# A change to a kernel

A Trainium2 kernel in raw Bass. Each change is traced through the code before it is run; then its result is given, and at the end why.

## The inputs

From the reference program:

~~~python
D_MODEL = 1024
BATCH = 1
SEQ = 256
DEPTH = 2
CHUNK = 64
Q_BLOCK = 128
N_A_LAYERS = DEPTH // 2
N_B_LAYERS = DEPTH - N_A_LAYERS
DIFF_HEADS = 8
DIFF_HEAD_DIM = D_MODEL // (2 * DIFF_HEADS)
DIFF_V_DIM = 2 * DIFF_HEAD_DIM
SB_HEADS = 16
SB_HEAD_DIM = D_MODEL // SB_HEADS
PEER_HEADS = 8
PEER_N_KEYS = 128
PEER_N_EXPERTS = PEER_N_KEYS * PEER_N_KEYS
PEER_TOPK = 16
PEER_QUERY_DIM = 128
PEER_HALF = PEER_QUERY_DIM // 2
PEER_TOKEN_BLOCK = 128
ROPE_THETA = 10000.0
LN_EPS = 1e-5
RMS_EPS = 1e-5
DEEPNORM_ALPHA = (2.0 * DEPTH) ** 0.25
DEEPNORM_BETA = (8.0 * DEPTH) ** -0.25
N_A_LAYERS_2 = DEPTH // 2
N_B_LAYERS_2 = DEPTH - N_A_LAYERS_2
D_FF = 2816
RMS_EPS_2 = 1e-6
RWKV_HEAD = 64
RWKV_HEADS = D_MODEL // RWKV_HEAD
DECAY_LORA = 64
AAA_LORA = 64
GATE_LORA = 128
GN_EPS = 64e-5
ATT_HEAD = 64
Q_HEADS = D_MODEL // ATT_HEAD
KV_HEADS = 4
GROUP = Q_HEADS // KV_HEADS
WINDOW = 128
BLOCK = 128
KV_WIDTH = KV_HEADS * ATT_HEAD
MASK_VALUE = -1e30
def setup_inputs(seed=0):
    out = dict(first_inputs(seed))
    for name, value in second_inputs(seed + 1).items():
        if name != "x":
            out[name + "_2"] = value
    return out
def setup_inputs(seed=0):
    import zlib
    import numpy as np
    out = dict(_drawn_inputs(seed))
    spreads = {}
    factors = {'subln_g_a': 2.849, 'rwkv_w1_2': 8.0, 'rwkv_w2_2': 8.0, 'attn_b_q_2': 7.433}
    for name, (base, spread) in spreads.items():
        noise = np.random.default_rng([zlib.crc32(name.encode()), seed]).standard_normal(out[name].shape)
        drawn = base * np.exp(spread * noise) if base else spread * noise
        out[name] = __import__('jax').numpy.asarray(drawn.astype(out[name].dtype))
    for name, factor in factors.items():
        out[name] = (out[name] * factor).astype(out[name].dtype)
    return out
~~~

## The kernel

This version passes the check below. Parts that the changes do not touch are left out, as marked.

~~~python
from contextlib import ExitStack
import math
import numpy as np
import concourse.bass as bass
from concourse import mybir
from concourse.alu_op_type import AluOpType as ALU
ACT = mybir.ActivationFunctionType
AX = mybir.AxisListType.X
F32 = mybir.dt.float32
R32 = mybir.dt.float32r
U32 = mybir.dt.uint32
P = 128
SEQ, D = 256, 1024
TB = SEQ // P
KT = D // P
HALF = 512
# ... lines 17 to 19 left out
HD = 64
DIFF_HEADS, HEADS = 8, 16
LAMBDA_INIT = 0.8 - 0.6 * math.exp(-0.3 * 0)
NKEY, TOPK, PH = 128, 16, 8
D_FF = 2816
FT = D_FF // P
KV_HEADS, GROUP = 4, 4
# ... lines 27 to 83 left out
class Line:
    def __init__(self, sem, engine):
        self.sem, self.engine, self.count, self.seen = sem, engine, 0, {}
    def wait(self, *marks):
        for m in marks:
            if m is None or self.seen.get(id(m.sem), 0) >= m.value:
                continue
            self.seen[id(m.sem)] = m.value
            if self.engine:
                self.engine.wait_ge(m.sem, m.value)
    def last(self):
        return Mark(self.sem, self.count) if self.count else None
    def do(self, make, *after, chain=True):
        self.wait(*after)
        if chain:
            self.wait(self.last())
        self.count += 1
        if self.engine:
            make(self.engine).then_inc(self.sem, 1)
        return self.last()
    def run(self, makes, *after):
        self.wait(*after)
        self.count += 1
        if self.engine:
            for make in makes:
                made = make(self.engine)
            made.then_inc(self.sem, 1)
        return self.last()
    def dma(self, out, in_, sem, value, *after):
        self.wait(*after)
# ... lines 114 to 116 left out
class Ring:
    def __init__(self, slots):
        self.slots, self.free, self.n = slots, [()] * len(slots), 0
    def take(self):
        self.at = self.n % len(self.slots)
        self.n += 1
        return self.slots[self.at], self.free[self.at], self.at
    def give(self, at, *marks):
        self.free[at] = marks
def bcast(ap, axis, n):
    a = ap.unsqueeze(axis)
    shape = list(a.shape)
    shape[axis] = n
    return a.broadcast_to(shape)
class Program:
    RAW, SPLIT = 3, 3
    def __init__(self, nc, dram, out, stages, ctx, placed, which=None, engine=None):
        self.nc, self.dram, self.out, self.ctx, self.placed = nc, dram, out, ctx, placed
# ... lines 135 to 140 left out
        sb = lambda *a: self.sb(ctx, *a)
        self.resid = sb("resid", [P, TB, D], F32)
        self.xt_hi = sb("xt_hi", [P, KT, SEQ], R32)
        self.xt_lo = sb("xt_lo", [P, KT, SEQ], R32)
        self.fixed = sb("fixed", [P, 2 * P], F32)
        self.ident, self.iota = self.fixed[:, 0:P], self.fixed[:, P:2 * P]
        self.chan = sb("chan", [P, N_CH], F32)
        self.raw = [sb(f"w_raw{i}", [P, D], F32) for i in range(self.RAW)]
        self.hi = [sb(f"w_hi{i}", [P, D], R32) for i in range(self.SPLIT)]
        self.lo = [sb(f"w_lo{i}", [P, D], R32) for i in range(self.SPLIT)]
        self.raw_sem = [self.sem(f"w_raw_loaded{i}") for i in range(self.RAW)]
        self.banks = [self.place(ctx, f"bank{i}", lambda: nc.psum_tensor(f"bank{i}", [P, HALF], F32))
                      for i in range(8)]
# ... lines 154 to 157 left out
        self.bank_free = [()] * 8
# ... lines 159 to 164 left out
    def sb(self, ctx, name, shape, dt=F32):
        self.n_names += 1
        name = f"{name}_{self.n_names}"
        return self.place(ctx, name, lambda: self.nc.sbuf_tensor(name, shape, dt))
    def load(self, out, in_, *after):
        self.n_load += 1
        return self.pool.dma(out, in_, self.sem(f"load{self.n_load}"), 16, *after)
# ... lines 172 to 174 left out
    def const(self, ctx, *names):
        got, marks = {}, []
# ... lines 177 to 184 left out
    def join(self):
        lines = (self.pe, self.act, self.dve, self.pool)
        marks = [a.last() for a in lines]
        for a in lines:
            a.wait(*marks)
    def prepare(self):
        n = self.prepared
        self.prepared += 1
        raw, hi, lo = self.raw[n % self.RAW], self.hi[n % self.SPLIT], self.lo[n % self.SPLIT]
# ... lines 194 to 210 left out
    def product_cols(self, name, bank, xh, xl, *after):
        hi, lo, ready = self.piece(name)
        out = self.banks[bank][:, 0:SEQ]
        makes = []
        for k in range(KT):
            wh, wl = hi[:, k * P:(k + 1) * P], lo[:, k * P:(k + 1) * P]
            for w, x in ((wh, xh), (wh, xl), (wl, xh)):
                first, final = not makes, len(makes) == 3 * KT - 1
                makes.append(lambda e, w=w, x=x, k=k, first=first, final=final: e.matmul(
                    out, w, x[:, k, :], start=first, stop=final))
        m = self.pe.run(makes, *ready, *self.bank_free[bank], *after)
        self.used_by(m)
        return m
    def rows_step(self, name, banks, xh, xl, first, final, *after):
        hi, lo, ready = self.piece(name)
        makes = []
        for tb in range(TB):
            sh, sl = xh[:, tb * P:(tb + 1) * P], xl[:, tb * P:(tb + 1) * P]
            for s, w, st, en in ((sh, hi, first, False), (sh, lo, False, False), (sl, hi, False, final)):
                for half in range(2):
                    b = self.banks[banks[tb * 2 + half]]
                    makes.append(lambda e, b=b, s=s, w=w, half=half, st=st, en=en: e.matmul(
                        b[:, :], s, w[:, half * HALF:(half + 1) * HALF], start=st, stop=en))
        free = [m for b in banks for m in self.bank_free[b]] if first else []
        m = self.pe.run(makes, *ready, *free, *after)
        self.used_by(m)
        return m
# ... lines 238 to 241 left out
    def transpose_split(self, src, src_mark, hi, lo, scale=None, tmp=None, dst_free=(), banks=(0, 1, 2, 3)):
        marks = []
        for n in range(KT // 2):
            b = banks[n % len(banks)]
            bank = self.banks[b]
# ... lines 247 to 255 left out
            wide = bank[:, :].rearrange("p (a t) -> p a t", a=2)
# ... lines 257 to 260 left out
            else:
                for i in range(2):
                    sc = scale(2 * n + i)
# ... lines 264 to 276 left out
    def transpose_plain(self, src, src_mark, dst, *after, banks=(4, 5, 6, 7)):
        for n in range(KT // 2):
            b = banks[n % len(banks)]
            bank = self.banks[b]
# ... lines 281 to 292 left out
        return self.transpose_split(self.resid, mark, self.xt_hi, self.xt_lo, dst_free=(self.pe.last(),))
# ... lines 294 to 296 left out
    def layer_norm(self, ctx, y, y_mark, g, b, *row_marks):
        st = self.sb(ctx, f"ln_stats{self.n_load}", [P, TB, 2, 6], F32)
        mv = self.sb(ctx, f"ln_mv{self.n_load}", [P, TB, 2], F32)
        self.dve.wait(y_mark)
        for tb in range(TB):
            for h in range(2):
                m = self.dve.do(lambda e: e.bn_stats(st[:, tb, h, :], y[:, tb, h * HALF:(h + 1) * HALF]))
        for tb in range(TB):
# ... lines 305 to 308 left out
        for tb in range(TB):
            self.dve.do(lambda e: e.tensor_scalar(y[:, tb, :], y[:, tb, :], mv[:, tb, 0:1], mv[:, tb, 1:2],
                                                  ALU.subtract, ALU.mult))
        for tb in range(TB):
            self.dve.do(lambda e: e.tensor_tensor(y[:, tb, :], y[:, tb, :], g[:, :], ALU.mult), *row_marks)
        for tb in range(TB):
# ... lines 315 to 317 left out
        for tb in range(TB):
# ... lines 319 to 322 left out
    def pre_norm(self, ctx, scale, hi, lo, tmp, dst_free=()):
# ... lines 324 to 326 left out
        for tb in range(TB):
            m = self.dve.do(lambda e: e.tensor_scalar(xn[:, tb, :], self.resid[:, tb, :], ss[:, tb:tb + 1], None,
                                                      ALU.mult), m)
        return self.transpose_split(xn, m, hi, lo, scale=scale, tmp=tmp, dst_free=dst_free)
# ... lines 331 to 338 left out
        for tb in range(TB):
# ... lines 340 to 344 left out
    def close_first(self, ctx, y, tag, banks, m):
        g = self.sb(ctx, f"row_g{tag}", [P, D], F32)
        b = self.sb(ctx, f"row_b{tag}", [P, D], F32)
        gm, bm = self.row(f"ln_g{tag}", g[:, :]), self.row(f"ln_b{tag}", b[:, :])
        for tb in range(TB):
            for h in range(2):
                bk = self.banks[banks[tb * 2 + h]]
                m = self.dve.do(lambda e: e.scalar_tensor_tensor(
                    y[:, tb, h * HALF:(h + 1) * HALF], self.resid[:, tb, h * HALF:(h + 1) * HALF], ALPHA,
                    bk[:, :], ALU.mult, ALU.add), m)
                self.bank_free[banks[tb * 2 + h]] = (m,)
        m = self.layer_norm(ctx, y, m, g, b, gm, bm)
        return self.refresh_xt(m)
    def out_rows(self, banks, dst, m, add=None):
        marks = []
        for tb in range(TB):
            for h in range(2):
                bk, d = self.banks[banks[tb * 2 + h]], dst[:, tb, h * HALF:(h + 1) * HALF]
# ... lines 363 to 369 left out
    def start(self):
        x = self.dram["x"].rearrange("(b p) d -> p b d", p=P)
        marks = [self.load(self.resid[:, :, :], x), self.load(self.fixed[:, :], self.dram["fixed"]),
                 self.load(self.chan[:, :], self.dram["chan"])]
        for line in (self.pe, self.act, self.dve, self.pool):
            line.wait(*marks)
        if self.stages[0] in ("diff", "peer0", "stick", "peer1"):
            self.refresh_xt(None)
    def finish(self):
        for tb in range(TB):
            self.pool.wait(self.dve.last())
        m = self.load(self.out.rearrange("(b p) d -> p b d", p=P), self.resid[:, :, :])
        self.pool.wait(m)
    def diff(self):
        with ExitStack() as ctx:
# ... lines 385 to 390 left out
            qt, kt = sb("qt", [P, KT, SEQ]), sb("kt", [P, KT, SEQ])
# ... lines 392 to 401 left out
            marks = []
# ... lines 403 to 420 left out
            a_ring = Ring([sb(f"a{i}", [P, SEQ]) for i in range(3)])
            at_ring = Ring([sb(f"at{i}", [P, SEQ]) for i in range(3)])
            st_ring = Ring([sb(f"st{i}", [P, 8]) for i in range(3)])
            score_bank, turn_bank, out_bank = Ring([0, 1, 2, 3]), Ring([4, 5]), Ring([6, 7])
            for b in range(8):
                self.bank_free[b] = ()
            for tb in range(TB):
                n = (tb + 1) * P
                mask = c["diff_mask"][:, tb * SEQ:tb * SEQ + n]
                for h in range(DIFF_HEADS):
                    s, s_free, s_at = s_ring.take()
                    st, st_free, st_at = st_ring.take()
                    for mp in range(2):
                        bk, b_free, b_at = score_bank.take()
                        bank = self.banks[bk]
                        r = slice(mp * HD, (mp + 1) * HD)
                        pm = self.pe.run([lambda e: e.matmul(bank[:, 0:n], qt[r, h, tb * P:(tb + 1) * P],
                                                             kt[r, h, 0:n], start=True, stop=True)], *b_free)
                        d = self.dve.do(lambda e: e.scalar_tensor_tensor(
                            s[:, mp, 0:n], bank[:, 0:n], scale, mask, ALU.mult, ALU.add), pm, *s_free, *st_free,
                            chain=False)
                        score_bank.give(b_at, d)
                    d = self.dve.do(lambda e: e.tensor_reduce(st[:, 0:2], s[:, :, 0:n], AX, ALU.max, negate=True), d)
                    for mp in range(2):
                        a = self.act.do(lambda e: e.activation(s[:, mp, 0:n], s[:, mp, 0:n], ACT.Exp,
                                                               bias=st[:, mp:mp + 1], accum_out=st[:, 2 + mp:3 + mp]),
                                        d, chain=False)
                    av, a_free, a_at = a_ring.take()
                    self.dve.do(lambda e: e.reciprocal(st[:, 4:6], st[:, 2:4]), a)
# ... lines 450 to 453 left out
                    d = self.dve.do(lambda e: e.scalar_tensor_tensor(av[:, 0:n], s[:, 1, 0:n], st[:, 6:7],
                                                                     av[:, 0:n], ALU.mult, ALU.add))
                    s_ring.give(s_at, d)
                    st_ring.give(st_at, d)
                    self.values(av, d, n, tb, h, a_ring, a_at, at_ring, turn_bank, out_bank,
                                v[:, :, h * P:(h + 1) * P], o)
            self.join()
            ss = sb("ss", [P, TB * DIFF_HEADS])
            ov = o[:, :, :].rearrange("p b (h d) -> p (b h) d", d=P)
            sq = q[:, :, :].rearrange("p b (h d) -> p (b h) d", d=P)
            self.dve.do(lambda e: e.tensor_tensor(sq, ov, ov, ALU.mult))
            self.dve.do(lambda e: e.tensor_reduce(ss[:, :], sq, AX, ALU.add))
            m = self.dve.do(lambda e: e.tensor_scalar(ss[:, :], ss[:, :], 1.0 / P, RMS_EPS, ALU.mult, ALU.add))
            m = self.inv_sqrt(ss[:, :], m)
            self.dve.do(lambda e: e.tensor_scalar(ss[:, :], ss[:, :], 1.0 - LAMBDA_INIT, None, ALU.mult))
            self.dve.do(lambda e: e.tensor_tensor(ov, ov, bcast(ss[:, :], 2, P), ALU.mult))
            m = self.dve.do(lambda e: e.tensor_tensor(ov, ov, bcast(small[:, 256:384], 1, TB * DIFF_HEADS), ALU.mult))
            marks = self.transpose_split(o, m, ot_hi, ot_lo)
            m = self.product_rows("w_o_a", (4, 5, 6, 7), ot_hi, ot_lo, *marks)
            self.close_first(ctx, k, "00", (4, 5, 6, 7), m)
            self.join()
    def values(self, av, av_mark, n, tb, h, a_ring, a_at, at_ring, turn_bank, out_bank, v, o):
        at, at_free, at_at = at_ring.take()
        tk, t_free, t_at = turn_bank.take()
        tbank = self.banks[tk]
        t = self.pe.run([lambda e, i=i: e.transpose(tbank[:, i * P:(i + 1) * P], av[:, i * P:(i + 1) * P], self.ident)
                         for i in range(n // P)], av_mark, *t_free)
        a_ring.give(a_at, t)
        a = self.act.do(lambda e: e.activation(at[:, 0:n], tbank[:, 0:n], ACT.Copy), t, *at_free, chain=False)
        turn_bank.give(t_at, a)
        ok, o_free, o_at = out_bank.take()
        obank = self.banks[ok]
        w = v.shape[-1]
        m = self.pe.run([lambda e, i=i: e.matmul(obank[:, 0:w], at[:, i * P:(i + 1) * P], v[:, i, :],
                                                 start=i == 0, stop=i == n // P - 1) for i in range(n // P)],
                        a, *o_free)
# ... lines 490 to 632 stand in the diff
            self.bank_free[b] = ()
        hidden = {}
        turn = 0
        def hid(i):
            nonlocal turn
            banks = []
            for _ in range(n_up):
                b = turn % 4
                turn += 1
                m = self.product_cols(up, b, xh, xl, *(after if i == 0 else ()))
                banks.append(b)
            bk = [self.banks[b] for b in banks]
            (g, ring, at), d, freed = activate(i, bk[0] if n_up == 1 else bk, m)
            for b in banks:
                self.bank_free[b] = (freed,)
            (gh, gl), gh_free, gh_at = gh_ring.take()
            a = self.act.do(lambda e: e.activation(gh[:, :], g[:, :], ACT.Copy), d, *gh_free, chain=False)
            d = self.dve.do(lambda e: e.tensor_tensor(gl[:, :], g[:, :], gh[:, :].bitcast(F32), ALU.subtract), a,
                            *gh_free, chain=False)
            ring.give(at, d)
            hidden[i] = (gh, gl, gh_at, a, d)
        hid(0)
        for i in range(tiles):
            if i + 1 < tiles:
                hid(i + 1)
            gh, gl, gh_at, a, d = hidden.pop(i)
            m = self.rows_step(down, (4, 5, 6, 7), gh[:, :], gl[:, :], i == 0, i == tiles - 1, a, d)
            gh_ring.give(gh_at, m)
        return m
    def stick(self):
        with ExitStack() as ctx:
            sb = lambda name, shape, dt=F32: self.sb(ctx, "sk_" + name, shape, dt)
            c, cm = self.const(ctx, "sb_keep", "sb_drop")
            self.dve.wait(*cm)
            kt, qt = sb("kt", [P, KT, SEQ]), sb("qt", [P, KT, SEQ])
            v, y, o = sb("v", [P, TB, D]), sb("y", [P, TB, D]), sb("o", [P, TB, D])
            ot_hi, ot_lo = sb("ot_hi", [P, KT, SEQ], R32), sb("ot_lo", [P, KT, SEQ], R32)
            last = (self.act.last(), self.dve.last())
            for j in range(KT):
                b = j % 4
                m = self.product_cols("kv_k", b, self.xt_hi, self.xt_lo, *last)
                a = self.act.do(lambda e: e.activation(kt[:, j, :], self.banks[b][:, 0:SEQ], ACT.Copy), m, chain=False)
                self.bank_free[b] = (a,)
            m = self.product_rows("kv_v", (4, 5, 6, 7), self.xt_hi, self.xt_lo)
            self.out_rows((4, 5, 6, 7), v, m)
            for j in range(KT):
                b = j % 4
                m = self.product_cols("sb_q", b, self.xt_hi, self.xt_lo)
                a = self.act.do(lambda e: e.activation(qt[:, j, :], self.banks[b][:, 0:SEQ], ACT.Copy), m, chain=False)
                self.bank_free[b] = (a,)
            self.join()
            scale = HD ** -0.5
            l_ring = Ring([sb(f"l{i}", [P, SEQ]) for i in range(3)])
            c_ring = Ring([sb(f"c{i}", [P, SEQ]) for i in range(3)])
            a_ring = Ring([sb(f"a{i}", [P, SEQ]) for i in range(3)])
            at_ring = Ring([sb(f"at{i}", [P, SEQ]) for i in range(3)])
            ones = sb("ones", [P, SEQ])
            self.dve.do(lambda e: e.memset(ones[:, :], 1.0))
            score_bank, turn_bank, out_bank = Ring([0, 1, 2, 3]), Ring([4, 5]), Ring([6, 7])
            for tb in range(TB):
                n = (tb + 1) * P
                keep, drop = (c[x][:, tb * SEQ:tb * SEQ + n] for x in ("sb_keep", "sb_drop"))
                for h in range(HEADS):
                    r = slice((h % 2) * HD, (h % 2 + 1) * HD)
                    bk, b_free, b_at = score_bank.take()
                    z = self.banks[bk]
                    pm = self.pe.run([lambda e: e.matmul(z[:, 0:n], qt[r, h // 2, tb * P:(tb + 1) * P],
                                                         kt[r, h // 2, 0:n], start=True, stop=True)], *b_free)
                    l, l_free, l_at = l_ring.take()
# ... lines 702 to 722 left out
            marks = self.transpose_split(o, self.act.last(), ot_hi, ot_lo)
# ... lines 724 to 726 left out
    def ffn(self, layer, which):
        tag = f"{layer}{which}"
        with ExitStack() as ctx:
            tmp = self.sb(ctx, f"ff_tmp{tag}", [P, KT, SEQ], F32)
            marks = self.pre_norm(ctx, lambda j: self.ch("pre", (layer * 3 + 2 * which) * 8 + j), self.xt_hi,
                                  self.xt_lo, tmp, (self.pe.last(),))
            g_ring = Ring([self.sb(ctx, f"ff_g{tag}{i}", [P, SEQ], F32) for i in range(2)])
            gh_ring = Ring([(self.sb(ctx, f"ff_hi{tag}{i}", [P, SEQ], R32),
                             self.sb(ctx, f"ff_lo{tag}{i}", [P, SEQ], R32)) for i in range(2)])
            def activate(i, banks, m):
                g, g_free, g_at = g_ring.take()
                a = self.act.do(lambda e: e.activation(g[:, :], banks[0][:, 0:SEQ], ACT.Silu), m, *g_free,
                                chain=False)
                d = self.dve.do(lambda e: e.tensor_tensor(g[:, :], banks[1][:, 0:SEQ], g[:, :], ALU.mult), a, m,
                                chain=False)
                return (g, g_ring, g_at), d, d
# ... lines 743 to 747 left out
    def swa_kv(self):
        ctx = self.ctx
        self.k_sh = self.sb(ctx, "k_shared", [P, KV_HEADS, SEQ], F32)
        self.v_sh = self.sb(ctx, "v_shared", [P, TB, 256], F32)
        with ExitStack() as ctx:
# ... lines 753 to 756 left out
            marks = self.pre_norm(ctx, lambda j: self.ch("kv_g", j), self.xt_hi, self.xt_lo, tmp, (self.pe.last(),))
# ... lines 758 to 762 left out
            for p in range(2):
                hi, lo, ready = self.piece("kv2_v")
# ... lines 765 to 782 left out
    def swa(self):
        with ExitStack() as ctx:
# ... lines 785 to 790 left out
            tmp, qt = sb("tmp", [P, KT, SEQ]), sb("qt", [P, KT, SEQ])
            o, y = sb("o", [P, TB, D]), sb("y", [P, TB, D])
            ot_hi, ot_lo = sb("ot_hi", [P, KT, SEQ], R32), sb("ot_lo", [P, KT, SEQ], R32)
            marks = self.pre_norm(ctx, lambda j: self.ch("pre", 4 * 8 + j), self.xt_hi, self.xt_lo, tmp,
# ... lines 795 to 801 left out
            self.dve.wait(*cm)
# ... lines 803 to 808 left out
            score_bank, turn_bank, out_bank = Ring([0, 1, 2, 3]), Ring([4, 5]), Ring([6, 7])
            for tb in range(TB):
                n = (tb + 1) * P
                mask = c["swa_mask"][:, tb * SEQ:tb * SEQ + n]
                for h in range(HEADS):
                    r = slice((h % 2) * HD, (h % 2 + 1) * HD)
                    g = h // GROUP
                    bk, b_free, b_at = score_bank.take()
                    bank = self.banks[bk]
# ... lines 818 to 841 left out
            marks = self.transpose_split(o, self.act.last(), ot_hi, ot_lo)
# ... lines 843 to 851 left out
    def mix_split(self, i, u, xx, xm, *after):
        m = self.mix(i, u, xx, xm, *after)
        free = self.pe.last()
# ... lines 855 to 857 left out
    def rwkv(self):
        dve, act, pe = self.dve, self.act, self.pe
        with ExitStack() as ctx:
# ... lines 861 to 872 left out
            with ExitStack() as c3:
# ... lines 874 to 886 left out
                dve.wait(*rm)
# ... lines 888 to 894 left out
                marks = self.transpose_split(y, m, self.xt_hi, self.xt_lo, dst_free=(pe.last(),))
# ... lines 896 to 899 left out
    def rwkv_inputs(self, ctx, ar, bt, kt, v, g, bonus, carry):
        dve, act, pe = self.dve, self.act, self.pe
        sb = lambda name, shape, dt=F32: self.sb(ctx, "ri_" + name, shape, dt)
        c, cm = self.const(ctx, "pair_ones", "head_ones")
        lora = {}
        for name, shape in (("w1", [P, KT, 64]), ("a1", [P, KT, 64]), ("g1", [P, KT, P]), ("w2", [64, D]),
                            ("a2", [64, D]), ("g2", [P, D])):
# ... lines 907 to 920 left out
        with ExitStack() as c0:
            xm = [self.sb(c0, f"ri_xm{i}", [P, KT, SEQ]) for i in range(2)]
            pe.wait(*cm)
# ... lines 924 to 1027 left out
    def rwkv_chunks(self, ctx, ar, bt, kt, v, y, carry):
        dve, act, pe = self.dve, self.act, self.pe
        sb = lambda name, shape, dt=F32: self.sb(ctx, "rc_" + name, shape, dt)
        c, cm = self.const(ctx, "gram_mask", "levels")
        dve.wait(*cm)
# ... lines 1033 to 1040 left out
        for tb in range(TB):
            ts = slice(tb * P, (tb + 1) * P)
            grams = []
            for h in range(HEADS):
                r, j, b = slice((h % 2) * HD, (h % 2 + 1) * HD), h // 2, h % 8
                bank = self.banks[b]
# ... lines 1047 to 1058 left out
            ident = bcast(self.ident, 1, 4)
            for level in range(LEVELS):
                lm = bcast(c["levels"][:, level * P:(level + 1) * P], 1, 4)
                for q in range(G4):
                    hs = slice(4 * q, 4 * q + 4)
                    prev = state_marks[q]
                    wide = lambda bank: bank[:, :].rearrange("p (h t) -> p h t", h=4)
# ... lines 1066 to 1100 left out
                    d2 = dve.do(lambda e: e.tensor_tensor(inv_t[:, hs, :], inv_t[:, hs, :], wide(b2), ALU.add),
                                m2, pe.last(), chain=False)
                    self.bank_free[i2] = (d2,)
                    state_marks[q] = (d2, d3)
            self.join()
            for b in range(8):
                self.bank_free[b] = ()
            def heads_product(banks, terms):
                makes = []
                for h in range(HEADS):
                    o = self.banks[banks[h % 2]][:, (h // 2) * HD:(h // 2 + 1) * HD]
                    ops = [t(h) for t in terms]
                    for i, (a, b) in enumerate(ops):
                        makes.append(lambda e, o=o, a=a, b=b, i=i, n=len(ops): e.matmul(
# ... lines 1115 to 1119 left out
            m = pe.run(heads_product((0, 1), [lambda h: (gram[:, h, 1, 0, :], vh(h))] + by_state(0)))
# ... lines 1121 to 1123 left out
            for e_ in range(2):
                a = act.do(lambda e: e.activation(z4[:, :, e_, :], self.banks[e_][:, :].rearrange(
                    "p (j i) -> p j i", i=HD), ACT.Copy), m)
            m = pe.run(heads_product((2, 3), [lambda h: (inv_t[:, h, :], z[:, h, :])]), a)
            for e_ in range(2):
                a = act.do(lambda e: e.activation(u4[:, :, e_, :], self.banks[2 + e_][:, :].rearrange(
                    "p (j i) -> p j i", i=HD), ACT.Copy), m)
            m = pe.run(heads_product((4, 5), [lambda h: (gram[:, h, 1, 1, :], vh(h)),
                                              lambda h: (gram[:, h, 0, 1, :], u[:, h, :])] + by_state(1)), a)
            for e_ in range(2):
                a = act.do(lambda e: e.activation(y4[:, :, e_, :], self.banks[4 + e_][:, :].rearrange(
                    "p (j i) -> p j i", i=HD), ACT.Copy), m)
            if tb == 0:
                self.join()
                for w, x in ((0, bt), (1, kt)):
                    for n in range(2):
                        b = self.banks[2 * w + n]
                        m = pe.run([lambda e, i=i: e.transpose(b[:, i * P:(i + 1) * P], x[:, 4 * n + i, ts], self.ident)
                                    for i in range(4)])
                        a = act.do(lambda e: e.activation(nat[:, w, 4 * n:4 * n + 4, :],
                                                          b[:, :].rearrange("p (k c) -> p k c", k=4), ACT.Copy), m)
                makes = []
                for j in range(KT):
                    o = self.banks[4 + j // 4][:, (j % 4) * P:(j % 4 + 1) * P]
                    uj = u[:, 2 * j:2 * j + 2, :].rearrange("p h i -> p (h i)")
                    makes.append(lambda e, o=o, j=j, uj=uj: e.matmul(o, nat[:, 0, j, :], uj, start=True, stop=False))
                    makes.append(lambda e, o=o, j=j: e.matmul(o, nat[:, 1, j, :], v[:, tb, j * P:(j + 1) * P],
                                                              start=False, stop=True))
                m = pe.run(makes, a)
                for n in range(2):
                    for half in range(2):
                        r = slice(half * HD, (half + 1) * HD)
                        src = self.banks[4 + n][:, :].rearrange("p (k c) -> p k c", k=4)[r, :, half * HD:(half + 1) * HD]
                        dve.do(lambda e: e.tensor_tensor(state[r, 4 * n:4 * n + 4, :], src,
                                                         bcast(carry[r, 4 * n:4 * n + 4], 2, HD), ALU.mult), m)
            self.join()
STAGES = ["diff", "peer0", "stick", "peer1", "ffn00", "rwkv", "ffn01", "kv", "ffn10", "swa", "ffn11"]
def piece_list(dram, stages):
    out = []
    cols = lambda name, a, lo=0, hi=None: [(name, a[i]) for i in range(lo, hi if hi is not None else a.shape[0])]
    def rows(name, a, block=0):
        return [(name, a[k * P:(k + 1) * P, block * D:(block + 1) * D]) for k in range(KT)]
    for s in stages:
        if s == "diff":
            for b in range(3):
                out += rows("qkv", dram["w_qkv"], b)
            out += rows("w_o_a", dram["w_o_a"])
# ... lines 1171 to 1181 stand in the diff
        elif s.startswith("ffn"):
            layer, which = int(s[3]), int(s[4])
            up = dram["ffn_in"][layer, which]
            down = dram["ffn_out"][layer, which]
            pair = lambda i: [("up", up[i]), ("up", up[FT + i])] if i < FT else []
            out += pair(0)
            for i in range(FT):
                out += pair(i + 1) + [("down", down[i * P:(i + 1) * P, :])]
        elif s == "rwkv":
            out += cols("rw_r", dram["rw_rk"], 0, 8) + cols("rw_k", dram["rw_rk"], 8, 16)
            out += rows("rw_v", dram["rw_v"]) + rows("rw_o", dram["rw_o"])
        elif s == "kv":
            out += cols("kv2_k", dram["kv2_k"]) + cols("kv2_v", dram["kv2_v"])
        elif s == "swa":
            out += cols("sw_q", dram["sw_q"]) + rows("sw_o", dram["sw_o"])
    return out
def build(nc, dram, out, stages=tuple(STAGES)):
    placed = {}
    with ExitStack() as ctx:
        go_through(Program(nc, dram, out, stages, ctx, placed))
        block = ctx.enter_context(nc.Block())
        @block.tensor
        def _(e):
            go_through(Program(nc, dram, out, stages, ctx, placed, "tensor", e))
        @block.scalar
        def _(e):
            go_through(Program(nc, dram, out, stages, ctx, placed, "scalar", e))
        @block.vector
        def _(e):
            go_through(Program(nc, dram, out, stages, ctx, placed, "vector", e))
        @block.gpsimd
        def _(e):
            go_through(Program(nc, dram, out, stages, ctx, placed, "gpsimd", e))
        @block.sync
        def _(e):
            go_through(Program(nc, dram, out, stages, ctx, placed, "sync", e))
def go_through(prog):
    prog.pieces = piece_list(prog.dram, prog.stages)
# ... lines 1220 to 1237 left out
def stationary_pieces(w):
    n = w.shape[-1]
    return w.reshape(KT, P, n // P, P).transpose(2, 1, 0, 3).reshape(n // P, P, D)
def lay_out(i):
# ... lines 1242 to 1245 left out
    bk = a["b_kv_2"][:256].reshape(KV_HEADS, 1, HD)
    consts, fixed = constants()
    keys = a["peer_sub_keys"]
    kd = np.zeros((DEPTH, 2, HD, PH, 2, NKEY), np.float32)
# ... lines 1250 to 1282 left out
def kernel(**inputs):
# ... lines 1284 to 1287 left out
    dram = {k[3:]: nc.dram_tensor(k, v.shape, F32, kind="ExternalInput").ap() for k, v in arrays.items()}
# ... lines 1289 to 1292 left out
~~~

## The check

Each version is built for the chip and then run in the instruction-level simulator with its race detector on. The run must end, and the outputs must be finite and agree with the reference within bounds. A version can fail by a data race, a semaphore race, a deadlock, NaN or inf, wrong values, a read of memory that it has not written, or a refusal by the build. The simulator fills memory that was never written with NaN and refuses most reads of bytes that still belong to an earlier tile.

## Change 1, to the kernel above

~~~diff
--- before.py
+++ after.py
@@ -490,143 +490,184 @@
         at_ring.give(at_at, m)
         a = self.act.do(lambda e: e.activation(o[:, tb, h * w:(h + 1) * w], obank[:, 0:w], ACT.Copy), m, chain=False)
         out_bank.give(o_at, a)
-    def top16(self, lists, vals, idx, n_lists):
+    def top16(self, lists, vals, idx, n_lists, cost):
         dve = self.dve
-        for half in range(2):
-            lo, hi = half * 8, half * 8 + 8
-            first, found = [], []
+        for lo, hi in ((0, 8), (8, 16)):
+            top, found = [], []
             for i in range(n_lists):
-                first.append(dve.do(lambda e: e.max(vals[:, i, lo:hi], lists[:, i, :]), chain=(half == 0 and i == 0)
-                                    or (half == 1 and i == 0)))
+                top.append(dve.do(lambda e: e.max(vals[:, i, lo:hi], lists[:, i, :]), chain=i == 0))
+                yield cost
             for i in range(n_lists):
                 found.append(dve.do(lambda e: e.max_index(idx[:, i, lo:hi], vals[:, i, lo:hi], lists[:, i, :]),
-                                    first[i], chain=False))
-            if half == 0:
+                                    top[i], chain=False))
+                yield cost
+            if lo == 0:
                 for i in range(n_lists):
                     dve.do(lambda e: e.match_replace(lists[:, i, :], vals[:, i, lo:hi], lists[:, i, :], FLT_MIN),
                            found[i], chain=False)
-        return dve.last()
+                    yield cost
     def peer(self, layer):
-        tag = f"{layer}1"
-        with ExitStack() as slots_ctx:
-            slot = self.sb(slots_ctx, f"pr_slot{layer}", [P, 3, SEQ], F32)
-            with ExitStack() as ctx:
-                sb = lambda name, shape, dt=F32: self.sb(ctx, f"pr{layer}_" + name, shape, dt)
-                qt = sb("qt", [P, PH, SEQ])
-                keys = sb("keys", [P, PH, 2 * NKEY])
-                km = self.load(keys[:, :, :], self.dram["keys"][layer])
-                marks = []
-                for h in range(PH):
-                    b = h % 4
-                    m = self.product_cols("pq", b, self.xt_hi, self.xt_lo, self.act.last(), self.dve.last())
-                    a = self.act.do(lambda e: e.activation(qt[:, h, :], self.banks[b][:, 0:SEQ], ACT.Copy), m,
+        EARLY = 72
+        with ExitStack() as ctx:
+            slot = self.sb(ctx, "pr_slot", [P, 3, SEQ], F32)
+            early = self.sb(ctx, "pr_early", [P, EARLY, SEQ], F32)
+            with ExitStack() as c1:
+                top = self.top_experts(c1, layer, slot)
+                next(top)
+                spent = 0.0
+                for i in range(EARLY):
+                    b = i % 4
+                    m = self.product_cols("u", b, self.xt_hi, self.xt_lo)
+                    a = self.act.do(lambda e: e.activation(early[:, i, :], self.banks[b][:, 0:SEQ], ACT.Gelu), m,
                                     chain=False)
                     self.bank_free[b] = (a,)
-                    marks.append(a)
-                sc = [sb(f"scores{tb}", [P, 2 * PH, NKEY]) for tb in range(TB)]
-                cand = sb("cand", [P, PH, TOPK * TOPK])
-                eq = sb("eq", [P, PH, TOPK * TOPK])
-                vals, idx = sb("vals", [P, 2 * PH, TOPK]), sb("idx", [P, 2 * PH, TOPK], U32)
-                idxf = sb("idxf", [P, 2 * PH, TOPK])
-                gs, gi = sb("gs", [P, PH, TOPK]), sb("gi", [P, PH, TOPK], U32)
-                gab, gabf = sb("gab", [P, PH, TOPK], U32), sb("gabf", [P, PH, TOPK])
-                sel = sb("sel", [P, 3, PH * TOPK])
-                den = sb("den", [P, PH])
-                score_bank = Ring([4, 5, 6, 7])
-                for tb in range(TB):
-                    for h in range(PH):
-                        bk, b_free, b_at = score_bank.take()
-                        bank = self.banks[bk]
-                        m = self.pe.run([lambda e: e.matmul(bank[:, 0:2 * NKEY], qt[:, h, tb * P:(tb + 1) * P],
-                                                            keys[:, h, :], start=True, stop=True)],
-                                        marks[h], km, *b_free, *self.bank_free[bk])
-                        a = self.act.do(lambda e: e.activation(
-                            sc[tb][:, 2 * h:2 * h + 2, :], bank[:, 0:2 * NKEY].rearrange("p (c k) -> p c k", c=2),
-                            ACT.Copy), m, chain=False)
-                        score_bank.give(b_at, a)
-                        self.bank_free[bk] = (a,)
-                    ready = a
-                    self.dve.wait(ready)
-                    self.top16(sc[tb], vals, idx, 2 * PH)
-                    self.dve.do(lambda e: e.tensor_copy(idxf[:, :, :], idx[:, :, :]))
-                    v4 = vals[:, :, :].rearrange("p (h c) k -> p h c k", c=2)
-                    i4 = idxf[:, :, :].rearrange("p (h c) k -> p h c k", c=2)
-                    c4 = cand[:, :, :].rearrange("p h (a b) -> p h a b", a=TOPK)
-                    e4 = eq[:, :, :].rearrange("p h (a b) -> p h a b", a=TOPK)
-                    self.dve.do(lambda e: e.tensor_tensor(c4, bcast(v4[:, :, 0, :], 3, TOPK),
-                                                          bcast(v4[:, :, 1, :], 2, TOPK), ALU.add))
-                    m = self.top16(cand, gs, gi, PH)
-                    gate = sel[:, 2, :].rearrange("p (h k) -> p h k", h=PH)
-                    m = self.dve.do(lambda e: e.tensor_tensor(gate, gs[:, :, :], bcast(gs[:, :, 0], 2, TOPK),
-                                                              ALU.subtract))
-                    a = self.act.do(lambda e: e.activation(gate, gate, ACT.Exp), m)
-                    self.dve.do(lambda e: e.tensor_reduce(den[:, :], gate, AX, ALU.add), a)
-                    self.dve.do(lambda e: e.reciprocal(den[:, :], den[:, :]))
-                    self.dve.do(lambda e: e.tensor_tensor(gate, gate, bcast(den[:, :], 2, TOPK), ALU.mult))
-                    iota16 = bcast(bcast(self.iota[:, 0:TOPK], 1, TOPK), 1, PH)
-                    for half in range(2):
-                        op, by = ((ALU.logical_shift_right, 4), (ALU.bitwise_and, 15))[half]
-                        self.dve.do(lambda e: e.tensor_scalar(gab[:, :, :], gi[:, :, :], by, None, op))
-                        self.dve.do(lambda e: e.tensor_copy(gabf[:, :, :], gab[:, :, :]))
-                        self.dve.do(lambda e: e.tensor_tensor(e4, bcast(gabf[:, :, :], 3, TOPK), iota16,
-                                                              ALU.is_equal))
-                        self.dve.do(lambda e: e.tensor_tensor(e4, e4, bcast(i4[:, :, half, :], 2, TOPK), ALU.mult))
-                        m = self.dve.do(lambda e: e.tensor_reduce(
-                            sel[:, half, :].rearrange("p (h k) -> p h k", h=PH), e4, AX, ALU.add))
-                    bank = self.banks[0]
-                    t = self.pe.run([lambda e, i=i: e.transpose(bank[:, i * P:(i + 1) * P], sel[:, i, :], self.ident)
-                                     for i in range(3)], m, *self.bank_free[0])
-                    a = self.act.do(lambda e: e.activation(
-                        slot[:, :, tb * P:(tb + 1) * P], bank[:, 0:3 * P].rearrange("p (i t) -> p i t", i=3),
-                        ACT.Copy), t)
-                    self.bank_free[0] = (a,)
-                    self.dve.wait(t)
+                    spent -= 1550.0
+                    while spent < 0:
+                        spent += next(top, 1e9)
+                for _ in top:
+                    pass
                 self.join()
-            with ExitStack() as gctx:
-                gates = self.sb(gctx, f"gates{layer}", [P, NKEY, SEQ], F32)
-                with ExitStack() as ctx:
-                    N = 4
-                    hot_ring = Ring([(self.sb(ctx, f"hot_i{layer}{i}", [P, N, P], F32),
-                                      self.sb(ctx, f"hot_j{layer}{i}", [P, N, P], F32)) for i in range(2)])
-                    g_bank = Ring([0, 1, 2, 3])
-                    for t0 in range(0, SEQ, N):
-                        (hi_, hj), h_free, h_at = hot_ring.take()
-                        for i in range(N):
-                            t = t0 + i
-                            self.dve.do(lambda e: e.tensor_scalar(
-                                hi_[:, i, :], self.iota, slot[:, 0, t:t + 1], None, ALU.is_equal), *h_free,
-                                chain=False)
-                            d = self.dve.do(lambda e: e.tensor_scalar(
-                                hj[:, i, :], self.iota, slot[:, 1, t:t + 1], slot[:, 2, t:t + 1], ALU.is_equal,
-                                ALU.mult), chain=False)
-                        bk, b_free, b_at = g_bank.take()
-                        bank = self.banks[bk]
-                        m = self.pe.run([lambda e, i=i, bank=bank: e.matmul(bank[:, i * P:(i + 1) * P], hj[:, i, :],
-                                                                            hi_[:, i, :], start=True, stop=True)
-                                         for i in range(N)], d, *b_free)
-                        hot_ring.give(h_at, m)
-                        a = self.act.do(lambda e: e.activation(
-                            gates[:, :, t0:t0 + N].rearrange("p i t -> p t i"),
-                            bank[:, :].rearrange("p (t i) -> p t i", t=N), ACT.Copy), m, chain=False)
-                        g_bank.give(b_at, a)
-                    self.join()
-                with ExitStack() as ctx:
-                    g_ring = Ring([self.sb(ctx, f"act{layer}{i}", [P, SEQ], F32) for i in range(2)])
-                    gh_ring = Ring([(self.sb(ctx, f"act_hi{layer}{i}", [P, SEQ], R32),
-                                     self.sb(ctx, f"act_lo{layer}{i}", [P, SEQ], R32)) for i in range(2)])
-                    def activate(i, bank, m):
-                        g, g_free, g_at = g_ring.take()
-                        a = self.act.do(lambda e: e.activation(g[:, :], bank[:, 0:SEQ], ACT.Gelu), m, *g_free,
-                                        chain=False)
-                        d = self.dve.do(lambda e: e.tensor_tensor(g[:, :], g[:, :], gates[:, i, :], ALU.mult), a,
-                                        chain=False)
-                        return (g, g_ring, g_at), d, a
-                    m = self.dense_pair("u", "v", NKEY, 1, activate, gh_ring)
-                    self.join()
-            with ExitStack() as ctx:
-                y = self.sb(ctx, f"pr_y{layer}", [P, TB, D], F32)
-                self.close_first(ctx, y, tag, (4, 5, 6, 7), m)
+            late = self.sb(ctx, "pr_late", [P, NKEY - EARLY, SEQ], F32)
+            with ExitStack() as c2:
+                N = 4
+                hot_ring = Ring([(self.sb(c2, f"hot_i{i}", [P, N, P], F32), self.sb(c2, f"hot_j{i}", [P, N, P], F32))
+                                 for i in range(2)])
+                g_bank = Ring([0, 1, 2, 3])
+                for t0 in range(0, SEQ, N):
+                    (hi_, hj), h_free, h_at = hot_ring.take()
+                    for i in range(N):
+                        t = t0 + i
+                        self.dve.do(lambda e: e.tensor_scalar(
+                            hi_[:, i, :], self.iota, slot[:, 0, t:t + 1], None, ALU.is_equal), *h_free,
+                            chain=False)
+                        d = self.dve.do(lambda e: e.tensor_scalar(
+                            hj[:, i, :], self.iota, slot[:, 1, t:t + 1], slot[:, 2, t:t + 1], ALU.is_equal,
+                            ALU.mult), chain=False)
+                    bk, b_free, b_at = g_bank.take()
+                    bank = self.banks[bk]
+                    m = self.pe.run([lambda e, i=i: e.matmul(bank[:, i * P:(i + 1) * P], hj[:, i, :],
+                                                             hi_[:, i, :], start=True, stop=True)
+                                     for i in range(N)], d, *b_free, *self.bank_free[bk])
+                    hot_ring.give(h_at, m)
+                    wide = bank[:, :].rearrange("p (t i) -> p t i", t=N)
+                    mine = early[:, :, t0:t0 + N].rearrange("p i t -> p t i")
+                    a = self.act.do(lambda e: e.activation(late[:, :, t0:t0 + N].rearrange("p i t -> p t i"),
+                                                           wide[:, :, EARLY:], ACT.Copy), m, chain=False)
+                    d = self.dve.do(lambda e: e.tensor_tensor(mine, mine, wide[:, :, 0:EARLY], ALU.mult), m,
+                                    chain=False)
+                    g_bank.give(b_at, a, d)
+                    self.bank_free[bk] = (a, d)
+                gated = self.dve.last()
                 self.join()
+            with ExitStack() as c3:
+                g_ring = Ring([self.sb(c3, f"pr_g{i}", [P, SEQ], F32) for i in range(2)])
+                marks = [gated] * EARLY
+                for i in range(EARLY, NKEY):
+                    b = i % 4
+                    m = self.product_cols("u", b, self.xt_hi, self.xt_lo)
+                    g, g_free, g_at = g_ring.take()
+                    a = self.act.do(lambda e: e.activation(g[:, :], self.banks[b][:, 0:SEQ], ACT.Gelu), m, *g_free,
+                                    chain=False)
+                    self.bank_free[b] = (a,)
+                    d = self.dve.do(lambda e: e.tensor_tensor(late[:, i - EARLY, :], late[:, i - EARLY, :], g[:, :],
+                                                              ALU.mult), a, chain=False)
+                    g_ring.give(g_at, d)
+                    marks.append(d)
+                gh_ring = Ring([(self.sb(c3, f"act_hi{i}", [P, SEQ], R32), self.sb(c3, f"act_lo{i}", [P, SEQ], R32))
+                                for i in range(2)])
+                split = {}
+                def split_acts(i):
+                    g = early[:, i, :] if i < EARLY else late[:, i - EARLY, :]
+                    (gh, gl), free, at = gh_ring.take()
+                    a = self.act.do(lambda e: e.activation(gh[:, :], g, ACT.Copy), marks[i], *free, chain=False)
+                    d = self.dve.do(lambda e: e.tensor_tensor(gl[:, :], g, gh[:, :].bitcast(F32), ALU.subtract), a,
+                                    *free, chain=False)
+                    split[i] = (gh, gl, at, a, d)
+                split_acts(0)
+                for i in range(NKEY):
+                    if i + 1 < NKEY:
+                        split_acts(i + 1)
+                    gh, gl, at, a, d = split.pop(i)
+                    m = self.rows_step("v", (4, 5, 6, 7), gh[:, :], gl[:, :], i == 0, i == NKEY - 1, a, d)
+                    gh_ring.give(at, m)
+                self.join()
+        with ExitStack() as ctx:
+            y = self.sb(ctx, "pr_y", [P, TB, D], F32)
+            self.close_first(ctx, y, f"{layer}1", (4, 5, 6, 7), m)
+            self.join()
+    def top_experts(self, ctx, layer, slot):
+        sb = lambda name, shape, dt=F32: self.sb(ctx, "pr_" + name, shape, dt)
+        qt = sb("qt", [P, PH, SEQ])
+        keys = sb("keys", [P, PH, 2 * NKEY])
+        km = self.load(keys[:, :, :], self.dram["keys"][layer])
+        sc = [sb(f"scores{tb}", [P, 2 * PH, NKEY]) for tb in range(TB)]
+        cand = sb("cand", [P, PH, TOPK * TOPK])
+        eq = sb("eq", [P, PH, TOPK * TOPK])
+        vals, idx = sb("vals", [P, 2 * PH, TOPK]), sb("idx", [P, 2 * PH, TOPK], U32)
+        idxf = sb("idxf", [P, 2 * PH, TOPK])
+        gs, gi = sb("gs", [P, PH, TOPK]), sb("gi", [P, PH, TOPK], U32)
+        gab, gabf = sb("gab", [P, PH, TOPK], U32), sb("gabf", [P, PH, TOPK])
+        sel = sb("sel", [P, 3, PH * TOPK])
+        den = sb("den", [P, PH])
+        ready = [None] * TB
+        for h in range(PH):
+            b = h % 4
+            m = self.product_cols("pq", b, self.xt_hi, self.xt_lo, self.act.last(), self.dve.last())
+            a = self.act.do(lambda e: e.activation(qt[:, h, :], self.banks[b][:, 0:SEQ], ACT.Copy), m, chain=False)
+            self.bank_free[b] = (a,)
+            for tb in range(TB):
+                bk = 4 + (2 * h + tb) % 4
+                bank = self.banks[bk]
+                m = self.pe.run([lambda e: e.matmul(bank[:, 0:2 * NKEY], qt[:, h, tb * P:(tb + 1) * P],
+                                                    keys[:, h, :], start=True, stop=True)],
+                                a, km, *self.bank_free[bk])
+                ready[tb] = self.act.do(lambda e: e.activation(
+                    sc[tb][:, 2 * h:2 * h + 2, :], bank[:, 0:2 * NKEY].rearrange("p (c k) -> p c k", c=2),
+                    ACT.Copy), m, chain=False)
+                self.bank_free[bk] = (ready[tb],)
+        yield 0.0
+        turned = None
+        v4 = vals[:, :, :].rearrange("p (h c) k -> p h c k", c=2)
+        i4 = idxf[:, :, :].rearrange("p (h c) k -> p h c k", c=2)
+        c4 = cand[:, :, :].rearrange("p h (a b) -> p h a b", a=TOPK)
+        e4 = eq[:, :, :].rearrange("p h (a b) -> p h a b", a=TOPK)
+        gate = sel[:, 2, :].rearrange("p (h k) -> p h k", h=PH)
+        iota16 = bcast(bcast(self.iota[:, 0:TOPK], 1, TOPK), 1, PH)
+        for tb in range(TB):
+            self.dve.wait(ready[tb])
+            yield from self.top16(sc[tb], vals, idx, 2 * PH, 250.0)
+            self.dve.do(lambda e: e.tensor_copy(idxf[:, :, :], idx[:, :, :]))
+            self.dve.do(lambda e: e.tensor_tensor(c4, bcast(v4[:, :, 0, :], 3, TOPK), bcast(v4[:, :, 1, :], 2, TOPK),
+                                                  ALU.add))
+            yield 2600.0
+            yield from self.top16(cand, gs, gi, PH, 400.0)
+            m = self.dve.do(lambda e: e.tensor_tensor(gate, gs[:, :, :], bcast(gs[:, :, 0], 2, TOPK), ALU.subtract),
+                            turned)
+            a = self.act.do(lambda e: e.activation(gate, gate, ACT.Exp), m)
+            yield 300.0
+            for half in range(2):
+                op, by = ((ALU.logical_shift_right, 4), (ALU.bitwise_and, 15))[half]
+                self.dve.do(lambda e: e.tensor_scalar(gab[:, :, :], gi[:, :, :], by, None, op))
+                self.dve.do(lambda e: e.tensor_copy(gabf[:, :, :], gab[:, :, :]))
+                yield 600.0
+                self.dve.do(lambda e: e.tensor_tensor(e4, bcast(gabf[:, :, :], 3, TOPK), iota16, ALU.is_equal))
+                yield 2300.0
+                self.dve.do(lambda e: e.tensor_tensor(e4, e4, bcast(i4[:, :, half, :], 2, TOPK), ALU.mult))
+                yield 2300.0
+                self.dve.do(lambda e: e.tensor_reduce(sel[:, half, :].rearrange("p (h k) -> p h k", h=PH), e4, AX,
+                                                      ALU.add), turned)
+                yield 2300.0
+            self.dve.do(lambda e: e.tensor_reduce(den[:, :], gate, AX, ALU.add), a)
+            self.dve.do(lambda e: e.reciprocal(den[:, :], den[:, :]))
+            m = self.dve.do(lambda e: e.tensor_tensor(gate, gate, bcast(den[:, :], 2, TOPK), ALU.mult))
+            yield 900.0
+            bank = self.banks[7]
+            turned = self.pe.run([lambda e, i=i: e.transpose(bank[:, i * P:(i + 1) * P], sel[:, i, :], self.ident)
+                                  for i in range(3)], m, *self.bank_free[7])
+            a = self.act.do(lambda e: e.activation(
+                slot[:, :, tb * P:(tb + 1) * P], bank[:, 0:3 * P].rearrange("p (i t) -> p i t", i=3), ACT.Copy),
+                turned, chain=False)
+            self.bank_free[7] = (a,)
     def dense_pair(self, up, down, tiles, n_up, activate, gh_ring, xh=None, xl=None, after=()):
         xh, xl = xh or self.xt_hi, xl or self.xt_lo
         for b in range(4):
@@ -1171,11 +1212,8 @@
         elif s.startswith("peer"):
             layer = int(s[4])
             out += cols("pq", dram["peer_q"][layer])
-            up = cols("u", dram["peer_u"][layer])
-            down = [("v", dram["peer_v"][layer, i * P:(i + 1) * P, :]) for i in range(NKEY)]
-            out.append(up[0])
-            for i in range(NKEY):
-                out += up[i + 1:i + 2] + [down[i]]
+            out += cols("u", dram["peer_u"][layer])
+            out += [("v", dram["peer_v"][layer, i * P:(i + 1) * P, :]) for i in range(NKEY)]
         elif s == "stick":
             out += cols("kv_k", dram["kv_k"]) + rows("kv_v", dram["w_kv"], 1) + cols("sb_q", dram["sb_q"])
             out += rows("w_o_b", dram["w_o_b"])
~~~

### Trace

1. Hunks in order.
- `top16` becomes a generator with the same `max`/`max_index`/`match_replace` waits.
- `peer`: `slot`, `early` [P,72,256] and `late` [P,56,256] replace `gates`. The 72 early "u" products (banks 0-3) are interleaved with `top_experts`.
- Gate loop (banks 0-3): ScalarE copies `wide[:, :, EARLY:]` into `late`, and VectorE now multiplies `early` by `wide[:, :, 0:EARLY]`.
- c3: 56 late "u" products, then `split_acts` and `rows_step("v")` on banks 4-7. `close_first` follows in a new context.
- `top_experts`: score banks `4 + (2*h+tb) % 4`, mark `turned`, transposes moved to bank 7, denominators moved after the index work.
- `piece_list`: 8 "pq", all "u", then all "v".

2. Does the piece order match the use order? `next(top)` runs the 8 "pq" products up to `yield 0.0`. Then come u0..u71, u72..u127 and v0..v127. That is the order of the new list, so the names line up.

3. Does SBUF fit? Bytes per partition that stay allocated:
- `resid` 8192, `xt_hi` plus `xt_lo` 16384, `fixed` 1024, nine weight buffers 36864. The sum is 62464, plus `chan`, whose `N_CH` is left out.
- Phase c1: `slot` 3072, `early` 73728, `qt` 8192, `keys` 8192, `sc` 16384, `cand` 8192, `eq` 8192, `vals`/`idx`/`idxf` 3072, `gs`/`gi`/`gab`/`gabf` 2048, `sel` 1536, `den` 32. The sum is 132640, so 195104 in all.
- Phase c2: 3072 + 73728 + `late` 57344 + hot tiles 8192 = 142336. The old phase held `slot` 3072 + `gates` 131072 + 8192 = 142336, the same figure. Total 204800.
- Phase c3: 134144 + 2048 + 4096 = 140288.
All totals stay about 8 KiB or more under the roughly 208 KiB (212992) usable, before `chan`, and none exceeds the old peak. `self.sb` appends `n_names`, so dropping `layer` from the names causes no clash.

4. Score banks in `top_experts`. h=0 uses banks 4 and 5, h=1 uses 6 and 7, h=2 uses 4 and 5 again, and h=7 uses 4+14%4=6 and 7. Each matmul waits on `a` (the `qt` copy), `km` and `self.bank_free[bk]`, which is set to `ready[tb]` after each copy. `ready[0]` ends as the h=7, tb=0 copy. All copies increment ScalarE's single counting semaphore, so that value is reached only after the earlier heads' copies. `self.dve.wait(ready[tb])` therefore covers `sc[tb]`.

5. Interleaving in c1. Trip i=0 writes bank 0 after `bank_free[0]` (the h=4 `qt` copy), applies Gelu into `early[:, 0, :]` and sets `bank_free[0]`. Trip i=4 waits for that Gelu, and i=71 uses bank 3. The generator touches only bank 7 after its first yield, so the banks are disjoint. Yield costs per tb are 80×250 + 2600 + 40×400 + 300 + 2×7500 + 900 = 54800, or 109600 for both, against 72×1550 = 111600. The generator ends near i=70, `next(top, 1e9)` then stops the `while`, and `for _ in top` is empty. The lambdas run inside `do` before any yield, so no loop variable goes stale.

6. The removed `self.dve.wait(t)`: can tb=1 overwrite `sel` while the tb=0 transposes read it? The first write is the `gate` subtract, which passes `turned`, and the `tensor_reduce` into `sel[:, half, :]` passes it too. `turned` holds the tb=0 transpose mark by then, which closes the hazard. The transposes wait on `m`, the last chained VectorE op, and on `bank_free[7]`: for tb=0 the h=7, tb=1 score copy, for tb=1 the earlier `slot` copy. The Exp on `gate` waits on `m`. The index ops between it and `tensor_reduce(den...)` touch `sel[:, 0:2]` only, and that reduce waits on `a`. The two `slot` copies write disjoint columns, so `chain=False` costs nothing there. In `top16` the second `max` round opens with `chain=i == 0`, which waits for the last `match_replace`.

7. Gate loop, who writes before the reads. `self.join()` at the end of c1 orders `slot` and `early` and frees c1's bytes for `late`. Trip t0=0: eight VectorE one-hot ops, then four matmuls fill `bank[:, 0:512]` of bank 0 with mark `m`. Partitions are j and columns are (t, i), so `wide[:, :, EARLY:]` is [P,4,56] and matches the `late` view. `wide[:, :, 0:EARLY]` is [P,4,72] and matches `mine`. The VectorE op has one PSUM input, which is legal. At t0=16 bank 0 comes round again and waits on both `a` and `d`. The last trip, t0=252, uses bank 63%4=3. The hot ring is still freed by `m`.

8. Is anything ordering the two readers of one bank? The lines are:
`a = self.act.do(... wide[:, :, EARLY:], ACT.Copy), m, chain=False)`
`d = self.dve.do(... wide[:, :, 0:EARLY], ALU.mult), m, chain=False)`
Both wait only on `m`. `d` does not pass `a`, and `chain=False` adds no wait. At t0=0 ScalarE has been idle since the join. VectorE has just issued the one-hot ops of that trip and sits at `wait_ge` on the PE mark, because the multiply is next in its program. One PE increment releases both, and they read bank 0 on all 128 partitions together: columns 72-127 of each 128-block against columns 0-71. The Trainium skill, "PSUM — Partial Sum Buffer", states that any two engines on one bank and quadrant collide. It says this includes a ScalarE read against a VectorE read at disjoint columns, and that the readers can get wrong data. The old loop had only ScalarE reading the bank, so this pair is new. It recurs on all 64 trips and is a PSUM bank conflict that no printed line closes.

9. Phase c3. The join closes c2. For i=72 the product goes to bank 0, Gelu writes `g` after `g_free`, and the multiply into `late[:, 0, :]` waits on `a`. Only ScalarE reads banks 0-3 here. `marks[i]` is `gated` for i<72 and the multiply's `d` from 72 to 127, so the indices align. In `split_acts`, `gh` waits on `marks[i]` and `free`. The subtract waits on `a`, which itself followed `marks[i]`. The ring has two slots: `split_acts(2)` takes slot 0 after `gh_ring.give(0, m)` of i=0. `rows_step` with `first` waits on `bank_free[4..7]`, all complete since the c1 join.

10. Values and close. Gelu(u_i·x) times gate is the same product as before, with the factors applied in the opposite order for early experts. Together `early` and `late` cover i=0..127 and all 256 tokens. `y` reuses freed bytes after the join, and `close_first` reads banks 4-7 after `m`. The removed `bank_free[b] = ()` reset of `dense_pair` only leaves already satisfied marks.

11. Weighing. Piece order, space, the `sel` reuse and the ring waits all close. The remaining fault is step 8: ScalarE and VectorE read the same PSUM bank, released by the same mark `m`, first at t0=0 of "peer0" and on every trip after. The bytes are disjoint and both accesses are reads, so a detector that tracked only bytes would let it through. The Trainium skill does not say how the simulator tracks this case. By the hardware rule it is a bank conflict, so the forecast is a data race in the gate loop.

Verdict before the run: it fails with a data race (chance of passing: 17 in 100).

### Result

The version failed with a data race.

~~~text
PsumBankConflict: PSUM bank conflict (core 0): Activation READ(bank0) and the earlier DVE READ(bank0) both use PSUM bank 0, partitions 0-31, and nothing orders them: the earlier instruction is DVE instruction #563 and engine Activation is only synchronized with DVE instructions through #562.
Prior Instruction I-28707 : DVE TensorTensor wait:S[tensor_done]>=215 out=[dt.float32@pr_early_48_set:[[18432, 128], [1, 4], [256, 72]]] in=[dt.float32@pr_early_48_set:[[18432, 128], [1, 4], [256, 72]], dt.float32@bank0_set:[[512, 128], [128, 4], [1, 72]]] op=AluOpType.mult  update:S[vector_done]++1
Current Instruction I-22693 : ACT Activation wait:S[tensor_done]>=215 out=[dt.float32@pr_late_64_set:[[14336, 128], [1, 4], [256, 56]]] in=[dt.float32@bank0_set+72:[[512, 128], [128, 4], [1, 56]], 0, 1, 0] func=ActivationFunctionType.Copy  update:S[scalar_done]++1
~~~

## Trying a fix

Step 8 found it: DVE #563 is the `mine` multiply, the Activation the `late` copy, both reading bank 0 at `tensor_done` 215; PE's mark carries DVE only through #562. The multiply must also wait for the copy's mark `a`. No other printed pair shows this slip.

~~~diff
--- before.py
+++ after.py
@@ -554,5 +554,5 @@
                     a = self.act.do(lambda e: e.activation(late[:, :, t0:t0 + N].rearrange("p i t -> p t i"),
                                                            wide[:, :, EARLY:], ACT.Copy), m, chain=False)
-                    d = self.dve.do(lambda e: e.tensor_tensor(mine, mine, wide[:, :, 0:EARLY], ALU.mult), m,
+                    d = self.dve.do(lambda e: e.tensor_tensor(mine, mine, wide[:, :, 0:EARLY], ALU.mult), m, a,
                                     chain=False)
                     g_bank.give(b_at, a, d)
~~~

With `a` among its waits, the multiply starts only after ScalarE has finished reading the bank, on all 64 trips. The next matmul there still waits for both marks. ScalarE waits only on PE in this loop, so no cycle of waits arises, and no space or count changes. The remaining risk is a later fault in c3 or the left-out piece code that the stop concealed; the printed orderings there hold. Chance of passing: 89 in 100.

The patched version passed the check.

The pass confirms that the copy's mark `a` orders the multiply behind the ScalarE read of the same bank; the patched version was not run on a chip. The patch cures the fault and keeps the whole change. It gives up the overlap of the two reads within a trip: VectorE now waits for the copy before the multiply and the next trip's one-hot tiles. `a` already follows `m`, so keeping `m` adds no order.

## Why change 1 failed

The deciding rule is in the Trainium skill, "PSUM — Partial Sum Buffer": two engines on one bank and 32-partition quadrant at once collide, read against read included, even at disjoint columns. In the kernel before the change a ScalarE copy of the whole bank stood here, and it was the bank's only reader.

By that page a chip is harmed too where the two reads overlap: status 1004 and mostly wrong data for colliding readers (not run).

The trace in hindsight. Step 8 decided it. The result settles step 11's doubt: the simulator tracks the bank and its partitions, not only bytes.

Step 1 is wrong to list `slot` among the tiles that replace `gates`: `slot` stood before the change, and `early` and `late` alone replace `gates`. Step 3 states its margin, about 8 KiB, before `chan`; `chan` and anything the left-out lines allocate would reduce it, so the margin itself rested on unseen lines. The comparison with the old 142336 is what closed it. Step 2 rested on the left-out `piece` and `prepare` bodies, and the passing run bears it out.

Step 10 names the wrong experts for the opposite order. By the printed operands, the old multiply and the early one both take the Gelu value first and the gate second; the late multiply takes the gate first. The product is the same either way.

The counts 62464, 132640, 140288, 54800 and 111600 recompute correctly. The trace named no second fault, and the patched version showed none.

To carry over. When a change lets two engines access one PSUM bank in the same 32-partition quadrant, reads included, check that some wait or chain of waits orders one access after the other; a shared wait on the matmul and disjoint columns do not order them.
